# A change to a kernel

A Trainium2 kernel in Tile. Each change is traced through the code before it is run; then its result is given, and at the end why.

## The inputs

From the reference program:

~~~python
D_MODEL = 2048
BATCH = 1
SEQ = 256
DEPTH = 1
GDN_HEADS = D_MODEL // 256
GDN_HEAD_DIM = 128
GDN_WIDTH = GDN_HEADS * GDN_HEAD_DIM
CONV_WIDTH = 4
CHUNK = 64
DSA_HEADS = D_MODEL // 256
DSA_HEAD_DIM = 128
DSA_WIDTH = DSA_HEADS * DSA_HEAD_DIM
IDX_HEADS = D_MODEL // 256
IDX_HEAD_DIM = 64
TOPK_MAX = 256
Q_BLOCK = 128
REL_BUCKETS = 32
REL_MAX_DIST = 128
D_FF = -(-8 * D_MODEL // (3 * 256)) * 256
DEEPNORM_ALPHA = (2 * DEPTH) ** 0.25
DEEPNORM_BETA = (8 * DEPTH) ** -0.25
LN_EPS = 1e-5
RMS_EPS = 1e-6
SPLIT_SIZES = (
    3 * GDN_WIDTH,
    GDN_HEADS,
    GDN_HEADS,
    GDN_WIDTH,
    DSA_WIDTH, DSA_WIDTH, DSA_WIDTH,
    IDX_HEADS * IDX_HEAD_DIM,
    IDX_HEAD_DIM,
    IDX_HEADS,
    D_MODEL,
    D_MODEL,
)
D_IN = sum(SPLIT_SIZES)
kernel_name = 'hybrid_gdn_dsa_deepnorm_block'
_drawn_inputs = setup_inputs
def setup_inputs(seed: int = 0) -> dict:
    key = jax.random.key(seed)
    ks = jax.random.split(key, 16)
    f32 = jnp.float32
    def nrm(k, shape, scale):
        return jax.random.normal(k, shape, f32) * scale
    x = nrm(ks[0], (BATCH, SEQ, D_MODEL), 1.0)
    rel_bias = nrm(ks[1], (REL_BUCKETS, DSA_HEADS), 0.5)
    w_in = nrm(ks[2], (DEPTH, D_MODEL, D_IN), D_MODEL ** -0.5)
    conv_w = nrm(ks[3], (DEPTH, CONV_WIDTH, 3 * GDN_WIDTH), CONV_WIDTH ** -0.5)
    a_log = jnp.log(jax.random.uniform(ks[4], (DEPTH, GDN_HEADS), f32, 1.0, 16.0))
    dt = jnp.exp(jax.random.uniform(ks[5], (DEPTH, GDN_HEADS), f32, math.log(1e-3), math.log(1e-1)))
    dt_bias = dt + jnp.log(-jnp.expm1(-dt))
    gdn_norm_w = 1.0 + nrm(ks[6], (DEPTH, GDN_HEAD_DIM), 0.02)
    w_branch_a = nrm(ks[7], (DEPTH, GDN_WIDTH, D_MODEL), GDN_WIDTH ** -0.5)
    w_branch_b = nrm(ks[8], (DEPTH, DSA_WIDTH, D_MODEL), DSA_WIDTH ** -0.5)
    w_out = nrm(ks[9], (DEPTH, D_MODEL, D_MODEL), DEEPNORM_BETA * D_MODEL ** -0.5)
    ln1_g = 1.0 + nrm(ks[10], (DEPTH, D_MODEL), 0.02)
    ln1_b = nrm(ks[11], (DEPTH, D_MODEL), 0.02)
    w_ffn_in = nrm(ks[12], (DEPTH, D_MODEL, 2 * D_FF), D_MODEL ** -0.5)
    w_ffn_out = nrm(ks[13], (DEPTH, D_FF, D_MODEL), DEEPNORM_BETA * D_FF ** -0.5)
    ln2_g = 1.0 + nrm(ks[14], (DEPTH, D_MODEL), 0.02)
    ln2_b = nrm(ks[15], (DEPTH, D_MODEL), 0.02)
    return {'x': x, 'rel_bias': rel_bias, 'w_in': w_in, 'conv_w': conv_w, 'a_log': a_log,
            'dt_bias': dt_bias, 'gdn_norm_w': gdn_norm_w, 'w_branch_a': w_branch_a,
            'w_branch_b': w_branch_b, 'w_out': w_out, 'ln1_g': ln1_g, 'ln1_b': ln1_b,
            'w_ffn_in': w_ffn_in, 'w_ffn_out': w_ffn_out, 'ln2_g': ln2_g, 'ln2_b': ln2_b}
def setup_inputs(seed=0):
    import zlib
    import numpy as np
    out = dict(_drawn_inputs(seed))
    spreads = {}
    factors = {'gdn_norm_w': 23.3,
     'ln1_g': 2.751,
     'ln1_b': 2.789,
     'ln2_g': 21.509,
     'ln2_b': 21.274,
     'rel_bias': 6.121}
    for name, (base, spread) in spreads.items():
        noise = np.random.default_rng([zlib.crc32(name.encode()), seed]).standard_normal(out[name].shape)
        drawn = base * np.exp(spread * noise) if base else spread * noise
        out[name] = __import__('jax').numpy.asarray(drawn.astype(out[name].dtype))
    for name, factor in factors.items():
        out[name] = (out[name] * factor).astype(out[name].dtype)
    return out
~~~

## The kernel

This version passes the check below. Parts that the changes do not touch are left out, as marked.

~~~python
import math
from contextlib import ExitStack
import concourse.bass as bass
import concourse.tile as tile
from concourse import mybir
from concourse._compat import with_exitstack
F32 = mybir.dt.float32
F32R = mybir.dt.float32r
U32 = mybir.dt.uint32
AF = mybir.ActivationFunctionType
OP = mybir.AluOpType
AX = mybir.AxisListType
PSUM = bass.MemoryType.PSUM
DRAM = bass.MemoryType.DRAM
P = 128
S = 256
D = 2048
KT = D // P
H = 8
NTB = S // P
D_FF = 5632
FT = D_FF // P
ALPHA = 2.0 ** 0.25
LN_EPS = 1e-5
RMS_EPS = 1e-6
HD_SCALE = 128 ** -0.5
BIG = 1e30
TAKEN = -3e38
TOPK = 64
LEAD = 70
LN1_AHEAD = ((20, 20, 20), (38, 32, 22))
X1T_WAIT = ((5, 1, 1, 1), (6, 1, 2, 2))
INV_WAIT = 6
VT_WAIT = 6
WQ = ((3, 5, 7, 9, 10, 12, 13, 16, 17, 19), (3, 5, 7, 8, 10, 12, 13, 16))
GQ = ((2, 4, 6),) * 4
OQ = (2, 4, 6)
WALL = sorted({*WQ[0], *WQ[1]})
FQ = ((4, 6), *[(2, 4, 6)] * 9)
OUT_AT = (8, 9, 10)
LN2_LOAD = (5, 7, 9, 11)
FETCH = (6, 8, 11, 14, 15, 18)
HELD = 4
N_WARM = 9
C_ID, C_TRI, C_ONE, C_M1, C_M2, C_M3, C_LV, C_SH = 0, 128, 256, 384, 512, 640, 768, 960
C_N = 1088
@with_exitstack
def block_kernel(ctx: ExitStack, tc: tile.TileContext, xT, x, cpack, onehot, relb, convw, alog, dtb, gnw,
                 ws, wws, win, wgt, wba, wbb, woa, wob, wfi, wfg, wfo, ln1g, ln1b, ln2g, ln2b, out):
    nc = tc.nc
    cst = ctx.enter_context(tc.tile_pool(name="cst", bufs=1, side="left"))
    wp = ctx.enter_context(tc.tile_pool(name="wp", bufs=4, side="left"))
    sm = ctx.enter_context(tc.tile_pool(name="sm", bufs=1, side="left"))
    acc = ctx.enter_context(tc.tile_pool(name="acc", bufs=4, space=PSUM))
    aux = ctx.enter_context(tc.tile_pool(name="aux", bufs=4, space=PSUM))
    dr = ctx.enter_context(tc.tile_pool(name="dr", bufs=1, space=DRAM))
    def ps_aux():
        return aux.tile([P, 512], F32, name="aux", tag="aux")
    def ps_acc():
        return acc.tile([P, 512], F32, name="acc", tag="acc")
    ident = cst.tile([P, P], F32, name="ident")
    ctx.enter_context(tc.manual_schedule(engines={mybir.EngineType.PE, mybir.EngineType.SP}))
    def chunk(src, pool=None, lead=LEAD):
        n = src.shape[1]
        pool = pool or wp
        with tc.high_priority(offset=lead):
            raw = wp.tile([P, n], F32, name="raw", tag="raw")
            nc.sync.dma_start(raw, src)
            hi = pool.tile([P, n], F32R, name="hi", tag="hi")
            nc.scalar.copy(hi, raw)
            lo = pool.tile([P, n], F32R, name="lo", tag="lo")
            nc.vector.tensor_sub(lo, raw, hi.bitcast(F32))
        return hi, lo
    chains = []
    done = {}
    clock = [0]
    def start(gen, at_once=False):
        chains.append([gen, clock[0] + (next(gen) if at_once else 0)])
    def tick():
        clock[0] += 1
        for ch in list(chains):
            wait = ch[1]
            if isinstance(wait, str):
                if wait not in done or done[wait] >= clock[0]:
                    continue
            elif wait > clock[0]:
                continue
            try:
                n = next(ch[0])
            except StopIteration:
                chains.remove(ch)
                continue
            ch[1] = n if isinstance(n, str) else clock[0] + n
    def event(name):
        done[name] = clock[0]
    def finish():
        while chains:
            tick()
    def ws_mm(pss, hi, lo, k0, kn, rh, rl, ncol):
        per = hi.shape[1] // (ncol * P)
        hv = hi.rearrange("p (k c) -> p k c", k=per)
        lv = lo.rearrange("p (k c) -> p k c", k=per)
        for kk in range(per):
            k = k0 + kk
            for c in range(ncol):
                o = pss[c // 2][:, (c % 2) * S:(c % 2 + 1) * S]
                wh = hv[:, kk, c * P:(c + 1) * P]
                wl = lv[:, kk, c * P:(c + 1) * P]
                nc.tensor.matmul(o, wh, rh[:, k, :], start=(k == 0 and c % 2 == 0), stop=False,
                                 skip_group_check=True)
                nc.tensor.matmul(o, wh, rl[:, k, :], start=False, stop=False, skip_group_check=True)
                nc.tensor.matmul(o, wl, rh[:, k, :], start=False, stop=(k == kn - 1),
                                 skip_group_check=True)
    def group_ws(srcs):
        pss = [ps_acc(), ps_acc()]
        for ci, src in enumerate(srcs):
            hi, lo = chunk(src)
            hv = hi.rearrange("p (k c) -> p k c", k=4)
            lv = lo.rearrange("p (k c) -> p k c", k=4)
            for kk in range(4):
                k = 4 * ci + kk
                cs = [slice(c * P, (c + 1) * P) for c in range(2)]
                for c in range(2):
                    nc.tensor.matmul(pss[c], hv[:, kk, cs[c]], X2[k // 4][:, k % 4], start=(k == 0), stop=False,
                                     skip_group_check=True)
                for c in range(2):
                    nc.tensor.matmul(pss[c][:, :S], lv[:, kk, cs[c]], xh[:, k, :], start=False, stop=(k == KT - 1),
                                     skip_group_check=True)
            tick()
        return pss
    def join(dst, ps):
        t = p1.tile([P, S], F32, name="half2", tag="half2", bufs=2)
        nc.scalar.copy(t, ps[:, S:])
        nc.vector.tensor_add(dst, ps[:, :S], t)
    def xs_mm(ps, hi, lo, ci, n, lh, ll, tb):
        hv = hi.rearrange("p (k c) -> p k c", k=2)
        lv = lo.rearrange("p (k c) -> p k c", k=2)
        for kk in range(2):
            k = 2 * ci + kk
            xh = lh[:, k, tb * P:(tb + 1) * P]
            xl = ll[:, k, tb * P:(tb + 1) * P]
            nc.tensor.matmul(ps, xh, hv[:, kk], start=(k == 0), stop=False)
            nc.tensor.matmul(ps, xh, lv[:, kk], start=False, stop=False)
            nc.tensor.matmul(ps, xl, hv[:, kk], start=False, stop=(k == 2 * n - 1))
    def block_xs(srcs, lh, ll, ps=ps_acc):
        pss = [ps(), ps()]
        for ci, src in enumerate(srcs):
            hi, lo = chunk(src)
            for tb in range(NTB):
                xs_mm(pss[tb], hi, lo, ci, len(srcs), lh, ll, tb)
            tick()
        return pss
    def block_xs_stag(srcs, lh, ll, extra, after):
        pss = [ps_acc(), ps_acc()]
        n = len(srcs)
        held = []
        for ci, src in enumerate(srcs):
            hi, lo = chunk(src, extra if n - 8 <= ci < n - 4 else None)
            xs_mm(pss[0], hi, lo, ci, n, lh, ll, 0)
            if ci < n - 8:
                xs_mm(pss[1], hi, lo, ci, n, lh, ll, 1)
            else:
                held.append((ci, hi, lo))
            tick()
        after(0, pss[0])
        for ci, hi, lo in held:
            xs_mm(pss[1], hi, lo, ci, n, lh, ll, 1)
            tick()
        after(1, pss[1])
    def split(hi, lo, src):
        nc.scalar.copy(hi, src)
        nc.vector.tensor_sub(lo, src, hi.bitcast(F32))
    def bc(ap, shape):
        return ap.to_broadcast(shape)
    def mm3(o, sh, sl, hi, lo, first, last):
        nc.tensor.matmul(o, sh, hi, start=first, stop=False)
        nc.tensor.matmul(o, sh, lo, start=False, stop=False)
        nc.tensor.matmul(o, sl, hi, start=False, stop=last)
    def pair_chunks(src, q, pool=None):
        return [chunk(src[2 * q + j], pool) for j in range(2)]
    def plain(bank, cks, sh, sl, q, j, n, tb, last):
        k = 2 * q + (j + n) % 2
        ts = slice(tb * P, tb * P + P)
        hi, lo = cks[j]
        cs = slice(n * 512, (n + 1) * 512)
        mm3(bank[2 * tb + n], sh[:, k, ts], sl[:, k, ts], hi[:, cs], lo[:, cs], q == 0 and j == 0, last and j == 1)
    def plain_pair(bank, src, sh, sl, q, last):
        cks = pair_chunks(src, q)
        for j in range(2):
            for n in range(2):
                for tb in range(NTB):
                    plain(bank, cks, sh, sl, q, j, n, tb, last)
            tick()
    def seven_pair(bank, wbank, src, sh, sl, q, form, home, first, last):
        with tc.high_priority(offset=LEAD):
            ra = home("wraw")
            nc.sync.dma_start(ra, src[2 * q])
            rb = wp.tile([P, 1024], F32, name="raw", tag="raw")
            nc.sync.dma_start(rb, src[2 * q + 1])
            form = form(q)
            def parts(v, hi, lo):
                nc.scalar.copy(hi, v)
                nc.vector.tensor_sub(lo, v, hi.bitcast(F32))
                return [(hi[:, i:i + 512], lo[:, i:i + 512]) for i in range(0, v.shape[1], 512)]
            def chunk_parts(v):
                n = v.shape[1]
                return parts(v, *(wp.tile([P, n], F32R, name=t, tag=t) for t in ("hi", "lo")))
            b11, b22 = chunk_parts(ra)
            b21, = chunk_parts(rb[:, :512])
            t13 = home("wt")
            nc.vector.tensor_tensor(t13.rearrange("p (a n) -> p a n", a=2), ra.rearrange("p (a n) -> p a n", a=2),
                                    bc(rb[:, None, 512:], [P, 2, 512]), op=OP.add)
            t24 = home("wt")
            nc.vector.tensor_add(t24[:, :512], t13[:, :512], ra[:, 512:])
            nc.vector.tensor_add(t24[:, 512:], t24[:, :512], rb[:, :512])
            t1, t3 = parts(t13, home("thi"), home("tlo"))
            t2, t4 = parts(t24, home("thi"), home("tlo"))
        ka, kb = 2 * q, 2 * q + 1
        t0, t1s = slice(0, P), slice(P, S)
        mm3(wbank[0], sh[:, ka, t0], sl[:, ka, t0], *b11, first, last)
        mm3(bank[1], *form(3), *b22, False, False)
        mm3(bank[0], sh[:, kb, t0], sl[:, kb, t0], *b21, False, False)
        tick()
        mm3(wbank[3], *form(0), *t1, first, last)
        mm3(wbank[2], *form(2), *t3, first, last)
        mm3(wbank[1], *form(1), *t2, first, last)
        mm3(bank[2], sh[:, kb, t1s], sl[:, kb, t1s], *t4, False, False)
        tick()
    def forms(g, a1, a2, b1, b2):
        nc.vector.tensor_sub(g[0], a2, b2)
        nc.vector.tensor_sub(g[1], a1, g[0])
        nc.vector.tensor_sub(g[2], a2, a1)
        nc.vector.tensor_sub(g[3], b1, g[1])
    padp = ctx.enter_context(tc.tile_pool(name="padp", bufs=1, side="right"))
    pad = padp.tile([P, 24], F32, name="pad")
    nc.vector.memset(pad, 0.0)
    pads = sm.tile([P, 16], F32, name="pads")
    nc.vector.memset(pads, 0.0)
    xs_ = ExitStack()
    xpool = xs_.enter_context(tc.tile_pool(name="xp", bufs=1, side="right"))
    X2 = [xpool.tile([P, KT // 4, 2, S], F32R, name=f"X2_{i}") for i in range(4)]
    XH = [t[:, :, 0] for t in X2]
    XL = [t[:, :, 1] for t in X2]
    class KV:
        def __init__(self, tiles):
            self.t = tiles
        def __getitem__(self, idx):
            p, k, r = idx
            return self.t[k // 4][p, k % 4, r]
    xh, xl = KV(XH), KV(XL)
    rp = ctx.enter_context(tc.tile_pool(name="rp", bufs=1, side="left", reuse_waits="tile"))
    ph1 = ExitStack()
    p1 = ph1.enter_context(tc.tile_pool(name="p1", bufs=1, side="left"))
    def T(name, shape, dtype=F32, tag=None):
        return p1.tile(shape, dtype, name=name, tag=tag or name)
    s_kT, s_qT = (rp.tile([P, H, S], F32, name=n, tag=f"x1_{tb}") for tb, n in enumerate(("s_kT", "s_qT")))
    s_vT = T("s_vT", [P, H, S])
    s_rv = T("s_rv", [P, NTB, H, P])
    s_mn = T("s_mn", [P, NTB, H, P])
    s_u = T("s_u", [P, NTB * H, P])
    s_t = T("s_t", [P, NTB * H, P])
    s_in = T("s_in", [P, NTB, H, P])
    s_bm = T("s_bm", [P, H, S])
    s_e = T("s_e", [P, 2, H, P])
    s_ak = T("s_ak", [P, 1024])
    s_sq = T("s_sq", [P, 1024])
    oh_ = T("oh_", [P, H, S], F32R)
    ol_ = T("ol_", [P, H, S], F32R)
    mnv = s_mn.rearrange("p a h d -> p (a h) d")
    kbv = s_t.rearrange("p (h t) d -> p h (t d)", h=H)
# ... lines 271 to 276 left out
    def C(o, n=P, p=P):
        return cp[:p, o - P:o - P + n]
    def t16(name):
        return T(name, [P, NTB, H])
    bidx = [0]
    def w_in_block():
        b = bidx[0]
        bidx[0] += 1
        return [win[b, i] for i in range(8)]
    gidx = [0]
    def groups(chain, ev, *args):
        for c in (0, 2):
            b = gidx[0]
            gidx[0] += 1
            start(chain(c, group_ws([wws[b, k] for k in range(4)]), ev if c else None, *args))
    def join_chain(c, pss, ev, dst, free=None):
        if free:
            yield free
        for i, ps in enumerate(pss):
            join(dst[:, c + i], ps)
        if ev:
            event(ev)
    def need(*names):
        for n in names:
            assert n in done, n
# ... lines 302 to 305 left out
    warm = sm.tile([P, 1], F32, name="warm")
# ... lines 307 to 318 left out
        for j, src in enumerate(parts):
# ... lines 320 to 341 left out
    d_tab = dr.tile([16, H, 384], F32, name="d_tab")
# ... lines 343 to 347 left out
    def rsqrt(dst, src, n):
        nc.gpsimd.tensor_tensor(dst, src, n, op=OP.pow)
    def taps(y, src, c):
        nc.scalar.activation(y, src, AF.Copy, scale=cw[:, c, 3:4])
        for j in (1, 2, 3):
            nc.vector.scalar_tensor_tensor(y[:, j:], src[:, :S - j], cw[:, c, 3 - j:4 - j], y[:, j:],
                                           op0=OP.mult, op1=OP.add)
    def conv_first(dst, pss):
        for i in range(4):
            taps(dst[:, i, :], pss[i // 2][:, (i % 2) * S:(i % 2 + 1) * S], 8 + i)
        nc.scalar.activation(dst[:, 0:4], dst[:, 0:4], AF.Silu)
    def conv_chain(c, pss, ev, dst, c0):
        pres = []
        for ps in pss:
            pre = p1.tile([P, S], F32, name="pre", tag="pre", bufs=2)
# ... lines 363 to 371 left out
    def v4(a):
        return a.rearrange("p (h j) -> p h j", h=4)
    def quad(fn, ps=ps_aux):
        a = ps()
        for i in range(4):
            fn(a[:, i * P:(i + 1) * P], i)
        return a
# ... lines 379 to 384 left out
        for tb in range(NTB):
# ... lines 386 to 427 left out
        for tb in range(NTB):
# ... lines 429 to 440 left out
    def sumsq_q(h0):
        sq = s_ak.rearrange("p (h t) -> p h t", h=4)
        nc.scalar.activation(sq, s_qT[:, h0:h0 + 4], AF.Square)
        yield 3
        for tb in range(NTB):
            a = quad(lambda o, i: nc.tensor.transpose(o, sq[:, i, tb * P:(tb + 1) * P], ident))
            nc.vector.tensor_reduce(ssq[:, tb, h0:h0 + 4, None], v4(a), axis=AX.X, op=OP.add)
    rk2, rk, nb, nbe, rkb = t16("rk2"), t16("rk"), t16("nb"), t16("nbe"), t16("rkb")
    rq2, rq, fo = t16("rq2"), t16("rq"), t16("fo")
    d_m = dr.tile([4, NTB * H, 32, 32], F32, name="d_m")
    d_x = dr.tile([4, NTB * H, 32, 32], F32, name="d_x")
    def merge(b):
        n = P // (2 * b)
        hi = (64, P) if n == 1 else (0, P)
# ... lines 455 to 505 left out
        for tb in range(NTB):
            for hh in range(2):
                def gram(o, i):
                    kk = s_kT[:, hh * 4 + i, tb * P:(tb + 1) * P]
                    nc.tensor.matmul(o, kk, kk, start=True, stop=True)
# ... lines 511 to 572 left out
        for tb in range(NTB):
# ... lines 574 to 585 left out
    def heads4(fn):
        for hh in range(2):
            a = quad(lambda o, i: fn(o, hh * 4 + i))
            yield v4(a), slice(hh * 4, hh * 4 + 4)
    def mm1(o, l, r):
        nc.tensor.matmul(o, l, r, start=True, stop=True)
# ... lines 592 to 628 left out
        for tb in range(NTB):
# ... lines 630 to 639 left out
    def index_chain():
        yield "qi"
        yield 1
        for tb in range(NTB):
# ... lines 644 to 646 left out
            for g0 in range(0, H, 2 * nh):
# ... lines 648 to 653 left out
                for odd in range(2):
                    rel = p1.tile([P, 512], F32, name="rel", tag="rel", bufs=2)
# ... lines 656 to 685 left out
    lg = {0: s_e[:, 0], 1: s_bm}
    def attend_chain():
# ... lines 688 to 691 left out
        for tb in range(NTB):
            ns = P * (tb + 1)
            nh = 512 // ns
            L = lg[tb]
# ... lines 696 to 716 left out
        yield 4
        for a, hs in heads4(lambda o, h: nc.tensor.transpose(o, lg[0][:, h, :], ident)):
            nc.scalar.copy(pt0[:, hs], a)
        yield 1
        for q in range(4):
            a = quad(lambda o, i: nc.tensor.transpose(o, lg[1][:, q * 2 + i // 2, (i % 2) * P:(i % 2 + 1) * P], ident))
            dst = pt1[:, q * 4:q * 4 + 4].rearrange("p h d -> p (h d)")
            if q % 2:
# ... lines 725 to 731 left out
        for tb in range(NTB):
            for hh in range(2):
                def pv(o, i):
                    h = hh * 4 + i
                    for kb in range(tb + 1):
                        nc.tensor.matmul(o, vb[:, kb, h * P:(h + 1) * P], pt0[:, h] if tb == 0 else pt1[:, h * 2 + kb],
                                         start=(kb == 0), stop=(kb == tb))
                a = quad(pv)
                hs = slice(hh * 4, hh * 4 + 4)
                split(oh_[:, hs, tb * P:(tb + 1) * P], ol_[:, hs, tb * P:(tb + 1) * P], v4(a))
            yield 1
        event("ob")
    zt = s_rv.rearrange("p a h d -> p a (h d)")
    def out_gate_chain():
        yield "z"
        nc.scalar.activation(s_rv, s_rv, AF.Silu)
        for tb in range(NTB):
            for h in range(H):
                nc.vector.scalar_tensor_tensor(so[:, tb, h], so[:, tb, h], fo[:, tb, h:h + 1], s_rv[:, tb, h],
                                               op0=OP.mult, op1=OP.mult)
                if h % 4 == 3:
# ... lines 753 to 755 left out
        for tb in range(NTB):
            for a, hs in heads4(lambda o, h: nc.tensor.transpose(o, so[:, tb, h, :], ident)):
                oh, ol = (t[:, hs, tb * P:(tb + 1) * P] for t in (oh_, ol_))
                nc.scalar.activation(oh, a, AF.Copy, scale=gnw_t[:, 0:1])
                nc.vector.scalar_tensor_tensor(ol, a, gnw_t[:, 0:1], oh.bitcast(F32), op0=OP.mult, op1=OP.subtract)
            yield 1
        event("oa")
    for ch in (gates_chain, key_chain, query_chain, value_chain, index_chain, attend_chain, out_gate_chain):
        start(ch())
    conv_first(s_kT, pss)
    event("kc0")
    for dst, h0, c0, ev in ((s_kT, 4, 12, "kc1"), (s_qT, 0, 0, "qc0"), (s_qT, 4, 4, "qc1"),
                            (s_vT, 0, 16, "vc0"), (s_vT, 4, 20, "vc1")):
        groups(conv_chain, ev, dst[:, h0:h0 + 4], c0)
    groups(join_chain, "qi", qiT)
    def token_block(dst, j, *free):
        pss = block_xs(w_in_block(), xh, xl)
        need(*free)
        for tb, ps in enumerate(pss):
            nc.scalar.copy(dst[:, tb, j * 512:(j + 1) * 512], ps)
    groups(join_chain, None, qbT[:, :4], "vt")
    groups(join_chain, None, qbT[:, 4:])
    groups(join_chain, None, kbv[:, :4], "inv")
    groups(join_chain, "kb", kbv[:, 4:], "inv")
    gates_home, gates_form = {}, {}
    def gates_buffers():
        for tag, dtype, old in (("wraw", F32, "s_e"), ("wt", F32, "s_bm"), ("thi", F32R, "s_in"), ("tlo", F32R, "s_u")):
            gates_home[tag] = [0, T("g_" + tag, [P, 2, 1024], dtype, tag=old)]
        for q, old in ((4, "s_ak"), (6, "s_sq")):
            t = T(f"g_form{q}", [P, 2, 4, P], F32R, tag=old)
            gates_form[q] = t[:, 0], t[:, 1]
        gates_form[2] = [p1.tile([P, 4, P], F32R, name="g_form2", tag="rel", bufs=2) for _ in range(2)]
    def home(tag):
        e = gates_home[tag]
        e[0] += 1
        return e[1][:, e[0] % 2]
    def forms_chain(room):
        for q in (2, 4, 6):
            yield 1
            x_form(q, gates_form[q], room[:, :512], room[:, 512:])
    def x_form(q, dst, x32, g):
        x32 = x32.rearrange("p (k t) -> p k t", k=2)
        g = g.rearrange("p (i t) -> p i t", i=4)
        ks = slice(2 * q % 4, 2 * q % 4 + 2)
        nc.vector.tensor_add(x32, XH[q // 2][:, ks].bitcast(F32), XL[q // 2][:, ks].bitcast(F32))
        forms([g[:, j] for j in range(4)], x32[:, 0, :P], x32[:, 0, P:], x32[:, 1, :P], x32[:, 1, P:])
        split(*dst, g)
    def sums_chain(v, wbank):
        p1_, n6, n7, n5 = wbank
        nc.scalar.copy(v[0], p1_)
        nc.scalar.copy(v[2], n6)
        nc.vector.tensor_sub(v[2], v[2], p1_)
        nc.vector.tensor_add(v[1], n5, v[2])
        yield 1
        nc.vector.tensor_add(v[2], v[2], n7)
        nc.vector.tensor_add(v[3], n5, v[2])
    def x_group(src, sevens, std, shared, form_of, home, sums, at={}):
        bank = [std() for _ in range(4)]
        for q in range(KT // 2):
            if q in at:
                at[q]()
            if q in sevens:
                if q == sevens[0]:
                    wbank = [shared() for _ in range(4)]
                seven_pair(bank, wbank, src, xh, xl, q, lambda q: lambda f: [t[:, f] for t in form_of[q]], home,
                           q == sevens[0], q == sevens[-1])
                if q == sevens[-1]:
                    start(sums(wbank))
            else:
                plain_pair(bank, src, xh, xl, q, q == KT // 2 - 1)
        return bank
    def gate_group(dst, i):
        c0 = i % 2 * 1024
        v = [dst[tb][:, c0 + n * 512:c0 + n * 512 + 512] for tb in range(NTB) for n in range(2)]
        std, shared = (ps_aux, ps_acc) if i % 2 else (ps_acc, ps_aux)
        bank = x_group(wgt[i], GQ[i], std, shared, gates_form, home, lambda wbank: sums_chain(v, wbank))
        for j in range(4):
            nc.vector.tensor_tensor(v[j], bank[j], v[j], op=OP.subtract if j == 2 else OP.add)
            nc.scalar.activation(v[j], v[j], AF.Sigmoid)
    def rows(t):
        return t.rearrange("p h t -> p (h t)")
    def transposed_split(src, j, tb):
        a = quad(lambda o, i: nc.tensor.transpose(o, src[tb][:, (j * 4 + i) * P:(j * 4 + i + 1) * P], ident))
        split(XH[j][:, :, tb * P:(tb + 1) * P], XL[j][:, :, tb * P:(tb + 1) * P], v4(a))
    def merged_chain(j):
        yield 1 if j < 3 else 2
        for tb in range(NTB):
            with tc.high_priority(offset=LEAD):
                transposed_split(ga, j, tb)
            yield 1
        if 2 * j in OQ:
            yield 1
            room = s_mn.rearrange("p a h d -> p (a h d)")
            x_form(2 * j, gates_form[2 * j], room[:, :512], room[:, 512:1024])
    gb = [rows(s_vT), rows(kbv)]
    token_block(vb, 0, "v1")
    token_block(vb, 1)
    event("vb")
    token_block(zt, 0)
    token_block(zt, 1)
    event("z")
    ga = [rows(s_kT), rows(s_qT)]
    need("lg", "ob", "o", "mask")
    gates_buffers()
    start(forms_chain(gb[1][:, 1024:]))
    for i in range(2):
        gate_group(gb, i)
    for j in range(4):
        js = slice(j * 512, (j + 1) * 512)
        for tb, ps in enumerate(block_xs([wbb[j, k] for k in range(4)], oh_, ol_, ps_aux if j == 3 else ps_acc)):
            nc.vector.tensor_mul(gb[tb][:, js], ps, gb[tb][:, js])
    event("bb")
    for i in range(2):
        gate_group(ga, 2 + i)
    need("oa")
    for j in range(4):
        js = slice(j * 512, (j + 1) * 512)
        for tb, ps in enumerate(block_xs([wba[j, k] for k in range(4)], oh_, ol_, ps_aux if j == 3 else ps_acc)):
            gv = ga[tb][:, js]
            with tc.high_priority(offset=LEAD if j == 3 else 0):
                nc.vector.tensor_mul(gv, ps, gv)
                nc.vector.tensor_add(gv, gv, gb[tb][:, js])
        start(merged_chain(j))
    x1 = [None, None]
    stats = {}
    def out_block(tb, g, n):
        j = 2 * g + n
        return x1[tb][:, j * 512:(j + 1) * 512]
    def seven_chain(g, wbank, m):
        p1_, n6, n7, n5 = wbank
        v11, v12, v21, v22 = (out_block(tb, g, n) for tb in range(NTB) for n in range(2))
        def scaled(v, other, op=OP.add):
            nc.vector.scalar_tensor_tensor(v, v, ALPHA, other, op0=OP.mult, op1=op)
        nc.scalar.copy(m, n6)
        scaled(v11, p1_)
        nc.vector.tensor_sub(m, m, p1_)
        yield 1
        scaled(v12, n5)
        scaled(v22, n5)
        yield 1
        nc.vector.tensor_add(v12, v12, m)
        nc.vector.tensor_add(m, m, n7)
        yield 1
        scaled(v21, m, OP.subtract)
        nc.vector.tensor_add(v22, v22, m)
    def add_out(tb, g, n, ps):
        v = out_block(tb, g, n)
        nc.vector.tensor_add(v, v, ps)
        if 2 * g + n == 0:
            stats[tb] = sm.tile([P, 4, 6], F32, name="stats", tag="stats", bufs=2)
        nc.vector.bn_stats(stats[tb][:, 2 * g + n, :], v)
    def load_x():
        for tb in range(NTB):
            x1[tb] = rp.tile([P, D], F32, name=f"x1_{tb}", tag=f"x1_{tb}")
            nc.gpsimd.dma_start(x1[tb], x[:, tb, :])
    bank = x_group(woa, OQ, ps_acc, ps_aux, gates_form, home,
                   lambda wbank: seven_chain(0, wbank, s_rv[:, 0].rearrange("p h d -> p (h d)")[:, :512]), {2: load_x})
    finish()
    for tb in range(NTB):
        for n in range(2):
            add_out(tb, 0, n, bank[2 * tb + n])
    ph1.close()
    d_x1 = dr.tile([NTB, P, D], F32, name="d_x1")
    fh = ExitStack()
    hp_ = fh.enter_context(tc.tile_pool(name="hp", bufs=1, side="left", reuse_waits="tile"))
    hH, hL = [None] * (FT // 4), [None] * (FT // 4)
    def h_tile(pool, i):
        hH[i], hL[i] = (pool.tile([P, 4, S], F32R, name=f"{hl}{i}", tag=f"{hl}{i}") for hl in ("hH", "hL"))
    d_h = dr.tile([FT // 4, 2, P, 1024], F32, name="d_h")
    def passing():
        return [hp_.tile([P, 4, S], F32R, name="pass", tag=f"{hl}0") for hl in ("hH", "hL")]
    def put_out(i, hl):
        for j, t in enumerate(hl):
            nc.gpsimd.dma_start(d_h[i, j], t.rearrange("p k t -> p (k t)").bitcast(F32))
    def fetch(i, j):
        t = (hH, hL)[j][i]
        nc.sync.dma_start(t.rearrange("p k t -> p (k t)").bitcast(F32), d_h[i, j])
# ... lines 933 to 936 left out
    gp = l1.enter_context(tc.tile_pool(name="gp1", bufs=1, side="left", reuse_waits="tile"))
    ex = l1.enter_context(tc.tile_pool(name="ex1", bufs=4, side="left", reuse_waits="tile"))
    hv = sm.tile([P, 1], F32, name="hv")
    nc.gpsimd.memset(hv, -0.5)
    def ln_load(pool, gsrc, bsrc):
        gt = pool.tile([P, D], F32, name="lng")
        bt = pool.tile([P, D], F32, name="lnb")
        nc.gpsimd.dma_start(gt, bass.AP(tensor=gsrc.tensor, offset=gsrc.offset, ap=[[0, P], [1, D]]))
        nc.gpsimd.dma_start(bt, bass.AP(tensor=bsrc.tensor, offset=bsrc.offset, ap=[[0, P], [1, D]]))
        return gt, bt
    def add_res(tb, j, ps):
        v = x1[tb][:, j * 512:(j + 1) * 512]
        nc.vector.scalar_tensor_tensor(v, v, ALPHA, ps, op0=OP.mult, op1=OP.add)
        nc.vector.bn_stats(stats[tb][:, j, :], v)
    def ln(tb, gt, bt, after, ahead=(0, 0, 0)):
        def first(j):
            v = x1[tb][:, j * 512:(j + 1) * 512]
            nc.vector.scalar_tensor_tensor(v, v, mv[:, 0:1], gt[:, j * 512:(j + 1) * 512],
                                           op0=OP.subtract, op1=OP.mult)
        def second(j):
            v = x1[tb][:, j * 512:(j + 1) * 512]
            nc.vector.scalar_tensor_tensor(v, v, rs, bt[:, j * 512:(j + 1) * 512], op0=OP.mult, op1=OP.add)
            after(j, v)
        with tc.high_priority(offset=ahead[0]):
            mv = sm.tile([P, 2], F32, name="mv", tag="mv", bufs=2)
            nc.vector.bn_aggr(mv, stats[tb].rearrange("p a b -> p (a b)"))
            ve = sm.tile([P, 1], F32, name="ve", tag="ve", bufs=2)
            nc.vector.tensor_scalar(ve, mv[:, 1:2], LN_EPS, None, op0=OP.add)
            rs = sm.tile([P, 1], F32, name="rs", tag="rs", bufs=2)
            rsqrt(rs, ve, hv)
            first(0)
        with tc.high_priority(offset=ahead[1]):
            second(0)
        with tc.high_priority(offset=ahead[2]):
            for j in (1, 2, 3):
                first(j)
                second(j)
    g1, b1 = ln_load(gp, ln1g, ln1b)
    for tb, ps in enumerate(block_xs([wob[0, i] for i in range(8)], xh, xl, ps_aux)):
        add_res(tb, 2, ps)
    def x1T_chain(tb):
        for j in range(4):
            yield X1T_WAIT[tb][j]
            with tc.high_priority(offset=3 * LEAD):
                transposed_split(x1, j, tb)
        if tb:
            event("x1")
    def wo_last(tb, ps):
        ahead = LN1_AHEAD[tb]
        with tc.high_priority(offset=ahead[0]):
            add_res(tb, 3, ps)
        ln(tb, g1, b1, lambda j, v: None, ahead)
        start(x1T_chain(tb))
    block_xs_stag([wob[1, i] for i in range(8)], xh, xl, ex, wo_last)
    fp = xs_.enter_context(tc.tile_pool(name="fp", bufs=1, side="right", reuse_waits="tile"))
    for tag, shape, dtype, n in (("v", [P, 512], F32, 4), ("fg", [P, 2, 4, P], F32, 1),
                                 ("gs", [P, 2, 2, 4, P], F32R, 1)):
        fp.tile(shape, dtype, name=tag, tag=tag, bufs=n)
    def fv():
        return fp.tile([P, 512], F32, name="v", tag="v", bufs=4)
    def gated(tb, ps):
        pv = ps.rearrange("p (f two c) -> p f two c", two=2, c=P)
        sg = fv()[:, :2 * P].rearrange("p (f c) -> p f c", f=2)
        nc.scalar.activation(sg, pv[:, :, 0, :], AF.Silu)
        nc.vector.tensor_mul(sg, pv[:, :, 1, :], sg)
        return sg
    def h_chain(j, tb, sg, ps):
        yield 2
        a = ps()
        for i in range(2):
            nc.tensor.transpose(a[:, i * P:(i + 1) * P], sg[:, i, :], ident)
        ts = slice(tb * P, tb * P + P)
        fs = slice(2 * j, 2 * j + 2)
        split(h_first[0][:, fs, ts], h_first[1][:, fs, ts], a[:, :2 * P].rearrange("p (k t) -> p k t", k=2))
        if j and tb:
            put_out(OUT_AT[2], h_first)
# ... lines 1013 to 1015 left out
    hp2 = fh.enter_context(tc.tile_pool(name="hp2", bufs=1, side="left", reuse_waits="tile"))
# ... lines 1017 to 1019 left out
    for tag, dtype, i in (("wraw", F32, 7), ("wt", F32, 8), ("thi", F32R, 9), ("tlo", F32R, 10)):
        f_home[tag] = [0, [hp2.tile([P, 1024], dtype, name=f"f_{tag}", tag=f"{hl}{i}") for hl in ("hH", "hL")]]
    def fhome(tag):
        e = f_home[tag]
        e[0] += 1
        return e[1][e[0] % 2]
    f_form = {}
    def f_forms_chain():
        yield "x1"
        for tb in range(NTB):
            yield 2
            nc.sync.dma_start(d_x1[tb], x1[tb])
        t = [rp.tile([P, 2, 2, 4, P], F32R, name="f_form", tag=f"x1_{tb}") for tb in range(NTB)]
        for i, q in enumerate((4, 2, 6)):
            yield 1
            f_form[q] = t[i // 2][:, i % 2, 0], t[i // 2][:, i % 2, 1]
            x_form(q, f_form[q], fv(), fv())
    start(f_forms_chain())
    for tb, ps in enumerate(block_xs([wfi[1, k] for k in range(8)], xh, xl)):
        start(h_chain(1, tb, gated(tb, ps), ps_acc))
    d_g = dr.tile([len(WALL), P, 1024], F32, name="d_g")
    def hidden_chain(i, bank, v, std):
        for tb in range(NTB):
# ... lines 1043 to 1046 left out
        for tb in range(NTB):
# ... lines 1048 to 1053 left out
        with tc.high_priority(offset=LEAD // 2):
            for tb in range(NTB):
                nc.scalar.copy(hq[tb], a[tb])
        at = OUT_AT[i - 1] if i < 3 else i - 3
# ... lines 1058 to 1060 left out
        for tb in range(NTB):
# ... lines 1062 to 1065 left out
        ps = [p for p in (2 * at, 2 * at + 1) if p in WALL]
        if ps:
            def pv(t, j):
                t = t.rearrange("p (q two t) -> p q two t", two=2, t=P)
                return t[:, slice(ps[0] % 2, ps[-1] % 2 + 1), j]
            n = len(ps)
            g = fp.tile([P, 2, 4, P], F32, name="fg", tag="fg", bufs=1)[:, :n]
            gi = [g[:, :, j] for j in range(4)]
            forms(gi, pv(hq[0], 0), pv(hq[1], 0), pv(hq[0], 1), pv(hq[1], 1))
            gs = fp.tile([P, 2, 2, 4, P], F32R, name="gs", tag="gs", bufs=1)[:, :n]
            split(gs[:, :, 0], gs[:, :, 1], g)
            for j, p in enumerate(ps):
                nc.gpsimd.dma_start(d_g[WALL.index(p)], gs[:, j].rearrange("p a b t -> p (a b t)").bitcast(F32))
    NG = FT // 4 - 1
    for i in range(1, NG + 1):
        std, shared = (ps_aux, ps_acc) if i % 2 else (ps_acc, ps_aux)
        sums = []
        def places():
            sums.extend(fv() for _ in range(4))
            return sums
        bank = x_group(wfg[i - 1], FQ[i - 1], std, shared, f_form, fhome, lambda wbank: sums_chain(places(), wbank))
        if i == NG:
            h_tile(hp2, 7)
        start(hidden_chain(i, bank, sums, std), at_once=True)
    hh_, hl_ = KV(hH), KV(hL)
    wq = mp_ = None
    def wq_tile(tag):
        return wq.tile([P, 1024], F32 if tag in ("wt", "wraw") else F32R, name=tag, tag=tag,
                       bufs=2 if tag in ("wt", "wraw") else 3)
    def streamed(q):
        gt = wq_tile("gt")
        nc.sync.dma_start(gt.bitcast(F32), d_g[WALL.index(q)])
        gt = gt.rearrange("p (a b t) -> p a b t", a=2, b=4)
        return lambda i: (gt[:, 0, i], gt[:, 1, i])
    wqs = ExitStack()
    def group(g, ps_std, ps_w, n):
        nonlocal wq, mp_
        bank = [ps_std() for _ in range(4)]
        for q in range(n):
            if not g and q == 2:
# ... lines 1106 to 1108 left out
                for tb in range(NTB):
                    x1[tb] = rp.tile([P, D], F32, name=f"x1_{tb}", tag=f"x1_{tb}")
                xs_.close()
                mp_ = fh.enter_context(tc.tile_pool(name="mp", bufs=1, side="right", reuse_waits="tile"))
                wq = wqs.enter_context(tc.tile_pool(name="wq", bufs=2, side="left", reuse_waits="tile"))
                for tag in ("tlo", "thi", "wt", "gt", "wraw"):
                    wq_tile(tag)
            if q == WQ[g][0]:
                wbank = [ps_w() for _ in range(4)]
            if g and q in LN2_LOAD:
                ln2_load(LN2_LOAD.index(q))
            if not g and q in FETCH:
                fetch(OUT_AT[0] + FETCH.index(q) // 2, FETCH.index(q) % 2)
            if not g and 15 <= q < 19:
                c, tb = divmod(q - 15, 2)
                cs = slice(c * 1024, c * 1024 + 1024)
                nc.sync.dma_start(x1[tb][:, cs], d_x1[tb, :, cs])
            if q in WQ[g]:
                seven_pair(bank, wbank, wfo[g], hh_, hl_, q, streamed, wq_tile, q == WQ[g][0], q == WQ[g][-1])
                if q == WQ[g][-1]:
                    start(seven_chain(g, wbank, mp_.tile([P, 512], F32, name="wm", tag="wm")))
            else:
                plain_pair(bank, wfo[g], hh_, hl_, q, q == FT // 2 - 1)
        return bank
    ln2_t = []
    def ln2_load(i):
        src = (ln2g, ln2b)[i // 2]
        ln2_t.append(hp_.tile([P, 1024], F32, name=f"ln2_{i}", tag=("hH0", "hL0", "hH1", "hL1")[i]))
        nc.gpsimd.dma_start(ln2_t[i], bass.AP(tensor=src.tensor, offset=src.offset + i % 2 * 1024, ap=[[0, P], [1, 1024]]))
    bank = group(0, ps_aux, ps_acc, FT // 2)
    assert not chains
    for tb in range(NTB):
        for n in range(2):
            add_out(tb, 0, n, bank[2 * tb + n])
    bank = group(1, ps_acc, ps_aux, FT // 2 - HELD)
    wqs.close()
    ex2 = fh.enter_context(tc.tile_pool(name="ex2", bufs=4, side="left", reuse_waits="tile"))
    held = []
    for q in range(FT // 2 - HELD, FT // 2):
        cks = pair_chunks(wfo[1], q, ex2 if q < FT // 2 - HELD // 2 else None)
        for j in range(2):
            for n in range(2):
                plain(bank, cks, hh_, hl_, q, j, n, 0, q == FT // 2 - 1)
            tick()
        held.append((q, cks))
    finish()
    class Halves:
        def __init__(self, *tiles):
            self.t = tiles
        def __getitem__(self, idx):
            i = idx[1].start
            return self.t[i // 1024][:, i % 1024:i % 1024 + 512]
    def ln2(tb):
        ln(tb, Halves(*ln2_t[:2]), Halves(*ln2_t[2:]), lambda j, v: (nc.sync if j % 2 else nc.scalar).dma_start(
            out[tb * P:(tb + 1) * P, j * 512:(j + 1) * 512], v))
    for n in range(2):
        add_out(0, 1, n, bank[n])
    ln2(0)
    for n in range(2):
        for q, cks in held:
            for j in range(2):
                plain(bank, cks, hh_, hl_, q, j, n, 1, q == FT // 2 - 1)
        add_out(1, 1, n, bank[2 + n])
    ln2(1)
# ... lines 1173 to 1197 left out
def _arrays(i):
    import numpy as np
    def ca(a):
        return np.ascontiguousarray(a)
    x = np.asarray(i["x"])[0]
    w = np.asarray(i["w_in"])[0]
    def tiled(m, kt, ncol=512):
        k, n = m.shape
        return ca(m.reshape(k // (kt * P), kt, P, n // ncol, ncol).transpose(3, 0, 2, 1, 4)
                  .reshape(n // ncol, k // (kt * P), P, kt * ncol))
    def paired(m):
        kt, ng = m.shape[0] // P, m.shape[1] // 1024
        v = m.reshape(kt // 2, 2, P, ng, 2, 512)
        c = [np.stack([v[:, j, :, :, 0], v[:, 1 - j, :, :, 1]], axis=3) for j in range(2)]
        v = np.stack(c, axis=1)
        return ca(v.transpose(3, 0, 1, 2, 4, 5).reshape(ng, kt, P, 1024))
    o = dict(qkv=0, a=3072, b=3080, z=3088, qb=4112, kb=5136, vb=6160, qi=7184, ki=7696, wi=7760, ga=7768, gb=9816)
    small = np.concatenate([w[:, o["ki"]:o["ki"] + 64], w[:, o["wi"]:o["wi"] + 8], w[:, o["a"]:o["a"] + 8],
                            w[:, o["b"]:o["b"] + 8], np.zeros((D, 40), w.dtype)], axis=1)
    seq = [(1024, 1024), (0, 1024), (2048, 1024), (o["qi"], 512), (o["qb"], 1024), (o["kb"], 1024),
           (o["vb"], 1024), (o["z"], 1024)]
    wi = np.concatenate([w[:, s:s + n] for s, n in seq], axis=1)
    fm = slice(512, 1024 * 5 + 512)
    tm = np.concatenate([wi[:, :512], wi[:, fm.stop:]], axis=1)
    wf = np.asarray(i["w_ffn_in"])[0]
    wf0 = ca(wf.reshape(D, 2, FT, P)[:, :, :4].transpose(0, 2, 1, 3).reshape(D, 1024))
    wf1 = ca(wf.reshape(D, 2, FT // 4, 512)[:, :, 1:].transpose(0, 2, 1, 3).reshape(D, 2 * D_FF - 1024))
    c, oh = _consts()
    cw = np.asarray(i["conv_w"])[0]
    return {
        "xT": ca(x.T.reshape(KT, P, S).transpose(1, 0, 2)),
        "x": ca(x.reshape(NTB, P, D).transpose(1, 0, 2)),
        "cpack": c,
        "onehot": oh,
        "relb": ca(np.asarray(i["rel_bias"])),
        "convw": ca(cw.T.reshape(24, P, 4).transpose(1, 0, 2)),
        "alog": ca(np.broadcast_to(np.asarray(i["a_log"]), (P, H))),
        "dtb": ca(np.broadcast_to(np.asarray(i["dt_bias"]), (P, H))),
        "gnw": ca(np.asarray(i["gdn_norm_w"]).reshape(P, 1)),
        "ws": tiled(small, 4, P)[0],
        "wws": tiled(wi[:, fm], 4, 256),
        "win": tiled(tm, 2),
        "wgt": paired(np.concatenate([w[:, o["gb"]:o["gb"] + 2048], w[:, o["ga"]:o["ga"] + 2048]], axis=1)),
        "wba": tiled(np.asarray(i["w_branch_a"])[0], 2),
        "wbb": tiled(np.asarray(i["w_branch_b"])[0], 2),
        "woa": paired(np.asarray(i["w_out"])[0][:, :1024])[0],
        "wob": tiled(np.asarray(i["w_out"])[0][:, 1024:], 2),
        "wfi": tiled(wf0, 2),
        "wfg": paired(wf1),
        "wfo": paired(np.asarray(i["w_ffn_out"])[0].reshape(FT // 4, 512, D)[[*range(3, FT // 4), 1, 2, 0]].reshape(D_FF, D)),
        "ln1g": ca(np.asarray(i["ln1_g"])[0]),
        "ln1b": ca(np.asarray(i["ln1_b"])[0]),
        "ln2g": ca(np.asarray(i["ln2_g"])[0]),
        "ln2b": ca(np.asarray(i["ln2_b"])[0]),
    }
def kernel(**inputs):
# ... lines 1254 to 1256 left out
    from concourse.bass_utils import run_bass_kernel_spmd as _run
    nc = _bacc.Bacc("TRN2", target_bir_lowering=False, num_devices=1)
    arrays, args = {}, []
    for name, a in _arrays(inputs).items():
        arrays[f"in_{name}_dram"] = a
        args.append(nc.dram_tensor(f"in_{name}_dram", a.shape, mybir.dt.from_np(a.dtype), kind="ExternalInput").ap())
    args.append(nc.dram_tensor("out_0_dram", (S, D), F32, kind="ExternalOutput").ap())
# ... lines 1264 to 1268 left out
~~~

## The check

Each version is built for the chip and then run in the instruction-level simulator with its race detector on. The run must end, and the outputs must be finite and agree with the reference within bounds. A version can fail by a data race, a semaphore race, a deadlock, NaN or inf, wrong values, a read of memory that it has not written, or a refusal by the build. The simulator fills memory that was never written with NaN and refuses most reads of bytes that still belong to an earlier tile. Tile gives a tile its slot at its first write; tiles of one tag take their slots in the order in which the code first writes them, while other ready work may be reordered; a deadlock over slots is found when the kernel is built.

## Change 1, to the kernel above

~~~diff
--- before.py
+++ after.py
@@ -33,7 +33,10 @@
 INV_WAIT = 6
 VT_WAIT = 6
 WQ = ((3, 5, 7, 9, 10, 12, 13, 16, 17, 19), (3, 5, 7, 8, 10, 12, 13, 16))
-GQ = ((2, 4, 6),) * 4
+GQ = ((2, 4, 6),) * 2 + ((0, 2, 4, 6),) * 2
+GO = (range(8),) * 2 + ((1, 3, 2, 4, 5, 0, 6, 7), (1, 0, 3, 2, 5, 4, 6, 7))
+ZQ = (2, 4, 6)
+ZO = (0, 1, 3, 5, 2, 4, 6, 7)
 OQ = (2, 4, 6)
 WALL = sorted({*WQ[0], *WQ[1]})
 FQ = ((4, 6), *[(2, 4, 6)] * 9)
@@ -46,7 +49,7 @@
 C_N = 1088
 @with_exitstack
 def block_kernel(ctx: ExitStack, tc: tile.TileContext, xT, x, cpack, onehot, relb, convw, alog, dtb, gnw,
-                 ws, wws, win, wgt, wba, wbb, woa, wob, wfi, wfg, wfo, ln1g, ln1b, ln2g, ln2b, out):
+                 ws, wws, win, wz, wgt, wba, wbb, woa, wob, wfi, wfg, wfo, ln1g, ln1b, ln2g, ln2b, out):
     nc = tc.nc
     cst = ctx.enter_context(tc.tile_pool(name="cst", bufs=1, side="left"))
     wp = ctx.enter_context(tc.tile_pool(name="wp", bufs=4, side="left"))
@@ -178,18 +181,18 @@
         nc.tensor.matmul(o, sl, hi, start=False, stop=last)
     def pair_chunks(src, q, pool=None):
         return [chunk(src[2 * q + j], pool) for j in range(2)]
-    def plain(bank, cks, sh, sl, q, j, n, tb, last):
+    def plain(bank, cks, sh, sl, q, j, n, tb, last, first=False):
         k = 2 * q + (j + n) % 2
         ts = slice(tb * P, tb * P + P)
         hi, lo = cks[j]
         cs = slice(n * 512, (n + 1) * 512)
-        mm3(bank[2 * tb + n], sh[:, k, ts], sl[:, k, ts], hi[:, cs], lo[:, cs], q == 0 and j == 0, last and j == 1)
-    def plain_pair(bank, src, sh, sl, q, last):
+        mm3(bank[2 * tb + n], sh[:, k, ts], sl[:, k, ts], hi[:, cs], lo[:, cs], first and j == 0, last and j == 1)
+    def plain_pair(bank, src, sh, sl, q, first, last):
         cks = pair_chunks(src, q)
         for j in range(2):
             for n in range(2):
                 for tb in range(NTB):
-                    plain(bank, cks, sh, sl, q, j, n, tb, last)
+                    plain(bank, cks, sh, sl, q, j, n, tb, last, first)
             tick()
     def seven_pair(bank, wbank, src, sh, sl, q, form, home, first, last):
         with tc.high_priority(offset=LEAD):
@@ -778,19 +781,24 @@
     groups(join_chain, None, kbv[:, :4], "inv")
     groups(join_chain, "kb", kbv[:, 4:], "inv")
     gates_home, gates_form = {}, {}
-    def gates_buffers():
-        for tag, dtype, old in (("wraw", F32, "s_e"), ("wt", F32, "s_bm"), ("thi", F32R, "s_in"), ("tlo", F32R, "s_u")):
-            gates_home[tag] = [0, T("g_" + tag, [P, 2, 1024], dtype, tag=old)]
+    def rows_buffers():
+        for tag, dtype, old in (("wraw", F32, "s_vT"), ("wt", F32, "s_t")):
+            gates_home[tag] = [0, T("z_" + tag, [P, 2, 1024], dtype, tag=old)]
+        for i, tag in enumerate(("thi", "tlo")):
+            gates_home[tag] = [0, rp.tile([P, 2, 1024], F32R, name="z_" + tag, tag=f"x1_{i}")]
         for q, old in ((4, "s_ak"), (6, "s_sq")):
             t = T(f"g_form{q}", [P, 2, 4, P], F32R, tag=old)
             gates_form[q] = t[:, 0], t[:, 1]
         gates_form[2] = [p1.tile([P, 4, P], F32R, name="g_form2", tag="rel", bufs=2) for _ in range(2)]
+    def gates_buffers():
+        for tag, dtype, old in (("wraw", F32, "s_e"), ("wt", F32, "s_bm"), ("thi", F32R, "s_in"), ("tlo", F32R, "s_u")):
+            gates_home[tag] = [0, T("g_" + tag, [P, 2, 1024], dtype, tag=old)]
     def home(tag):
         e = gates_home[tag]
         e[0] += 1
         return e[1][:, e[0] % 2]
-    def forms_chain(room):
-        for q in (2, 4, 6):
+    def forms_chain(qs, room):
+        for q in qs:
             yield 1
             x_form(q, gates_form[q], room[:, :512], room[:, 512:])
     def x_form(q, dst, x32, g):
@@ -809,9 +817,11 @@
         yield 1
         nc.vector.tensor_add(v[2], v[2], n7)
         nc.vector.tensor_add(v[3], n5, v[2])
-    def x_group(src, sevens, std, shared, form_of, home, sums, at={}):
+    def x_group(src, sevens, std, shared, form_of, home, sums, at={}, order=range(KT // 2)):
         bank = [std() for _ in range(4)]
-        for q in range(KT // 2):
+        bank[1], bank[2] = bank[2], bank[1]
+        sevens = [q for q in order if q in sevens]
+        for q in order:
             if q in at:
                 at[q]()
             if q in sevens:
@@ -822,16 +832,22 @@
                 if q == sevens[-1]:
                     start(sums(wbank))
             else:
-                plain_pair(bank, src, xh, xl, q, q == KT // 2 - 1)
+                plain_pair(bank, src, xh, xl, q, q == order[0], q == order[-1])
         return bank
     def gate_group(dst, i):
         c0 = i % 2 * 1024
         v = [dst[tb][:, c0 + n * 512:c0 + n * 512 + 512] for tb in range(NTB) for n in range(2)]
-        std, shared = (ps_aux, ps_acc) if i % 2 else (ps_acc, ps_aux)
-        bank = x_group(wgt[i], GQ[i], std, shared, gates_form, home, lambda wbank: sums_chain(v, wbank))
+        std, shared = (ps_aux, ps_acc) if i in (0, 3) else (ps_acc, ps_aux)
+        bank = x_group(wgt[i], GQ[i], std, shared, gates_form, home, lambda wbank: sums_chain(v, wbank), order=GO[i])
         for j in range(4):
             nc.vector.tensor_tensor(v[j], bank[j], v[j], op=OP.subtract if j == 2 else OP.add)
             nc.scalar.activation(v[j], v[j], AF.Sigmoid)
+    def z_group():
+        v = [zt[:, tb, n * 512:(n + 1) * 512] for tb in range(NTB) for n in range(2)]
+        bank = x_group(wz, ZQ, ps_acc, ps_aux, gates_form, home, lambda wbank: sums_chain(v, wbank),
+                       {ZQ[0]: lambda: need("ob")}, ZO)
+        for j in range(4):
+            nc.vector.tensor_tensor(v[j], bank[j], v[j], op=OP.subtract if j == 2 else OP.add)
     def rows(t):
         return t.rearrange("p h t -> p (h t)")
     def transposed_split(src, j, tb):
@@ -847,22 +863,25 @@
             yield 1
             room = s_mn.rearrange("p a h d -> p (a h d)")
             x_form(2 * j, gates_form[2 * j], room[:, :512], room[:, 512:1024])
-    gb = [rows(s_vT), rows(kbv)]
     token_block(vb, 0, "v1")
     token_block(vb, 1)
     event("vb")
-    token_block(zt, 0)
-    token_block(zt, 1)
+    need("lg", "o", "mask")
+    rows_buffers()
+    start(forms_chain(ZQ, gates_home["wt"][1][:, 0]))
+    z_group()
     event("z")
-    ga = [rows(s_kT), rows(s_qT)]
-    need("lg", "ob", "o", "mask")
+    gb = [T(f"gb{tb}", [P, D], tag=t) for tb, t in enumerate(("s_vT", "s_t"))]
     gates_buffers()
-    start(forms_chain(gb[1][:, 1024:]))
     for i in range(2):
         gate_group(gb, i)
+    ga = [rp.tile([P, D], F32, name=f"ga{tb}", tag=f"x1_{tb}") for tb in range(NTB)]
+    late = T("g_form0", [P, 2, 4, P], F32R, tag="s_rv")
+    gates_form[0] = late[:, 0], late[:, 1]
+    start(forms_chain((0,), gates_home["wt"][1][:, 0]))
     for j in range(4):
         js = slice(j * 512, (j + 1) * 512)
-        for tb, ps in enumerate(block_xs([wbb[j, k] for k in range(4)], oh_, ol_, ps_aux if j == 3 else ps_acc)):
+        for tb, ps in enumerate(block_xs([wbb[j, k] for k in range(4)], oh_, ol_, ps_acc if j == 2 else ps_aux)):
             nc.vector.tensor_mul(gb[tb][:, js], ps, gb[tb][:, js])
     event("bb")
     for i in range(2):
@@ -909,7 +928,7 @@
             x1[tb] = rp.tile([P, D], F32, name=f"x1_{tb}", tag=f"x1_{tb}")
             nc.gpsimd.dma_start(x1[tb], x[:, tb, :])
     bank = x_group(woa, OQ, ps_acc, ps_aux, gates_form, home,
-                   lambda wbank: seven_chain(0, wbank, s_rv[:, 0].rearrange("p h d -> p (h d)")[:, :512]), {2: load_x})
+                   lambda wbank: seven_chain(0, wbank, mnv.rearrange("p t d -> p (t d)")[:, 1024:1536]), {2: load_x})
     finish()
     for tb in range(NTB):
         for n in range(2):
@@ -1128,7 +1147,7 @@
                 if q == WQ[g][-1]:
                     start(seven_chain(g, wbank, mp_.tile([P, 512], F32, name="wm", tag="wm")))
             else:
-                plain_pair(bank, wfo[g], hh_, hl_, q, q == FT // 2 - 1)
+                plain_pair(bank, wfo[g], hh_, hl_, q, q == 0, q == FT // 2 - 1)
         return bank
     ln2_t = []
     def ln2_load(i):
@@ -1236,7 +1255,8 @@
         "gnw": ca(np.asarray(i["gdn_norm_w"]).reshape(P, 1)),
         "ws": tiled(small, 4, P)[0],
         "wws": tiled(wi[:, fm], 4, 256),
-        "win": tiled(tm, 2),
+        "win": tiled(tm[:, :1536], 2),
+        "wz": paired(tm[:, 1536:])[0],
         "wgt": paired(np.concatenate([w[:, o["gb"]:o["gb"] + 2048], w[:, o["ga"]:o["ga"] + 2048]], axis=1)),
         "wba": tiled(np.asarray(i["w_branch_a"])[0], 2),
         "wbb": tiled(np.asarray(i["w_branch_b"])[0], 2),
~~~

### Trace

1. Hunks in order.
 - Constants: `GQ` gains q=0 for groups 2 and 3; `GO` and `ZO` are new orders, and `ZQ` names the sevens of z.
 - Signature: `wz` between `win` and `wgt`.
 - `plain`/`plain_pair`: the start flag comes from `first`.
 - `rows_buffers`: p1 tags s_vT, s_t, s_ak, s_sq, rel; rp tags x1_0, x1_1. `gates_buffers` keeps s_e, s_bm, s_in, s_u.
 - `forms_chain(qs, room)`.
 - `x_group`: swaps two bank names and takes `order`.
 - `gate_group`: PSUM pools chosen again. `z_group` is new and writes `zt` (s_rv).
 - Main line: the two z token blocks go; gb, ga and g_form0 become new tiles; the wbb pools change.
 - `woa`: scratch moves from s_rv to s_mn.
 - `group` passes `q == 0`; `_arrays` cuts `tm`.

2. Start flags: does every bank get its clear before anything else? ZO = (0,1,3,5,2,4,6,7): q=0 is plain, `first and j == 0` is true, and j=0 visits bank[0], bank[2], bank[1], bank[3]. Each is cleared once over its full 512 columns. GO[2] and GO[3] begin with 1, which is not in (0,2,4,6), so plain again. `seven_pair` passes False to `bank`, so it must never come first, and it does not. All orders end with 7, plain, so `last` closes all four banks. The Trainium skill's PSUM page says a matmul without first_mm adds only where the bit is set; here the clearing matmul precedes on the same queue, whose matmuls run in order. The flags hold.

3. The held loop calls `plain` without `first`, so it is False. It starts at q=18 of 22, and bank was opened at q=0 in `group(1)`, where `plain_pair(..., q == 0, ...)` gives True. WQ starts at 3 in both groups, so q=0 is plain there.

4. wbank: `sevens = [q for q in order if q in sevens]` gives [2,4,6] for z, [2,4,0,6] for group 2, [0,2,4,6] for group 3. `q == sevens[0]` opens, and all four wbanks get `first`; `q == sevens[-1]` is 6 each time, followed by q=7 with two ticks. The first tick runs `sums_chain` through `v[1]`, the second the rest. wbank is therefore read out before `x_group` returns. The value is right too: each q's seven products supply the same block product as the plain path, and the order of q does not alter a sum over k.

5. Swap: `bank[1], bank[2] = bank[2], bank[1]` renames before any write. Plain then writes the four allocated tiles in allocation order. Consumers index the same list, so content follows name.

6. PSUM occupancy, four acc and four aux.
 - z: std acc, shared aux from position 4.
 - Group 0: std aux, shared acc. z's acc banks are read by the four `tensor_tensor` of `z_group`, and its aux by sums.
 - Group 1: std acc, shared aux. Each pool was emptied by group 0's sums or final adds.
 - wbb: aux, aux, acc, aux, two tiles each.
 - Group 2: std acc, shared aux at position 2, after 4 ticks.
 - Group 3: std aux, shared acc at position 1; group 2's acc banks are already read.
 - wba j=0..2: acc, while `merged_chain` takes aux, which group 3's adds have released.
 No pool is asked for a fifth live tile by these lines.

7. Do chains ask for aux while all four are held? `attend_chain` uses `quad`, hence aux. `z_group` takes aux only at q=2, and `{ZQ[0]: lambda: need("ob")}` runs before `wbank` is made. Its last printed act is `event("ob")`, so that closes. During group 0 aux is std from tick 0; `out_gate_chain` then does Silu and multiplies into `so`, with no PSUM in the printed part. Its transposes write `oh_`, which wbb still reads as the "ob" result, so correct old values need them after "bb". The lines between are left out. After "bb", group 2 gives 4 ticks before its aux wbank, as before the change.

8. Asserts: `need("lg", "o", "mask")` now comes right after the vb blocks, 16 ticks earlier than the old place, and "ob" must come within the 8 ticks of q=0,1,3,5. The waits that decide this are in left-out parts of `index_chain`, `attend_chain` and `value_chain`. The printed tail of `attend_chain` after the transposes is one yield per tb, which fits 8 ticks. This stays unproved, but no printed line contradicts it.

9. Retagged buffers before "ob": which are written? `forms_chain` writes z_wt (s_t), rel, s_ak, s_sq at ticks 2 to 4 or so. `kbv` is the s_t view, filled by the "kb" joins, and "lg" is asserted. z_wraw, z_thi and z_tlo are first touched in `seven_pair`, after "ob" in code order; high priority cannot pass a tracked release. `attend_chain` visibly uses `s_e`, `s_bm`, vb, pt0, pt1; the homes of the last three are left out. s_e, s_bm, s_in and s_u are taken only by `gates_buffers`, after "z". Sizes: z_wraw and z_wt hold 2048 floats as s_vT and s_t do; z_thi matches s_kT.

10. Room: `gates_home["wt"][1][:, 0]` is [P,1024], cut into 512 and 512. `x_form` fills x32, then g, before reading them. `home("wt")` later returns half 1, then half 0; writes to half 0 wait by tracking on the same tile.

11. s_rv reuse: g_form0 is [P,2,4,P], 1024 floats in a 2048 slot. It is first written one tick into wbb. The last s_rv readers are the out gate multiplies, 16 of them in four batches after "z", and groups 0 and 1 give 32 ticks. `zt` is not named later, and the woa scratch has left s_rv. Could that new scratch clash? It is columns 1024:1536 of s_mn, while `merged_chain` uses 0:1024. Disjoint.

12. Forms lifetime: 2, 4, 6 are made once during z and read by z and the four gate groups. Only `merged_chain` rewrites them, from the merged activations, during wba and woa. Correct operands.

13. rp tags: s_kT, then z_thi, ga0, x1_0. ga0 is first written by group 2's sums, after z ended. `load_x` at woa q=2 follows 4 ticks; `merged_chain(3)` runs its transposes at ticks 3 and 4. All ga reads precede x1 in code.

14. Host side: the fm stop is 5632, so `tm` has 512+1024+1024 = 2560 columns. `tm[:, :1536]` gives 3 blocks, and `w_in_block` is called three times (first conv, vb, vb). `tm[:, 1536:]` is z, 1024 wide, `paired(...)[0]` is [16,128,1024], and q=7 reads 14 and 15. Dict order matches the signature. z results land as tb, n in `zt[:, tb, n*512:]`, with subtraction at j=2 as in the gates.

15. Weighing: every printed access has a prior writer and a tracked order. The riskiest new access is `x_form` into z_wt, s_ak and s_sq while attention is unfinished; for s_t it is closed by `need("lg", "o", "mask")`, with attention's hidden homes the remaining doubt, then the tick count of step 8. The forecast is a pass.

Verdict before the run: it passes the check (chance of passing: 79 in 100).

### Result

The version passed the check. It also gave the right result on a Trainium2 chip.

## Why change 1 passed

A near version deadlocked:

~~~text
DeadlockException: Deadlock detected!
Tile hi_5150 (needed by I-5151, InstTensorCopy from kernel.py::73) is waiting for a slot of tag 'hi' (without tag= or offset=, a tile's tag is its name) of pool 'wp' (bufs=4); all of that tag's slots are held by hi_5075, hi_5081, hi_5112, hi_5116.
Tile aux_5059 (needed by I-5060, InstMatmult from kernel.py::760) is waiting for a slot of tag 'aux' (without tag= or offset=, a tile's tag is its name) of pool 'aux' (bufs=4); all of that tag's slots are held by aux_5002, aux_5003, aux_5004, aux_5005.
[cut]
~~~

From that version to this one:

~~~diff
--- before.py
+++ after.py
@@ -35,5 +35,5 @@
 WQ = ((3, 5, 7, 9, 10, 12, 13, 16, 17, 19), (3, 5, 7, 8, 10, 12, 13, 16))
 GQ = ((2, 4, 6),) * 2 + ((0, 2, 4, 6),) * 2
-GO = (range(8),) * 2 + ((1, 0, 3, 2, 5, 4, 6, 7),) * 2
+GO = (range(8),) * 2 + ((1, 3, 2, 4, 5, 0, 6, 7), (1, 0, 3, 2, 5, 4, 6, 7))
 ZQ = (2, 4, 6)
 ZO = (0, 1, 3, 5, 2, 4, 6, 7)
@@ -877,7 +877,7 @@
         gate_group(gb, i)
     ga = [rp.tile([P, D], F32, name=f"ga{tb}", tag=f"x1_{tb}") for tb in range(NTB)]
-    late = T("late", [P, 2, 1024], F32R, tag="s_rv")
-    gates_form[0] = [late[:, 0, i * 512:(i + 1) * 512].rearrange("p (i t) -> p i t", i=4) for i in range(2)]
-    start(forms_chain((0,), late[:, 1].bitcast(F32)))
+    late = T("g_form0", [P, 2, 4, P], F32R, tag="s_rv")
+    gates_form[0] = late[:, 0], late[:, 1]
+    start(forms_chain((0,), gates_home["wt"][1][:, 0]))
     for j in range(4):
         js = slice(j * 512, (j + 1) * 512)
@@ -929,5 +929,5 @@
             nc.gpsimd.dma_start(x1[tb], x[:, tb, :])
     bank = x_group(woa, OQ, ps_acc, ps_aux, gates_form, home,
-                   lambda wbank: seven_chain(0, wbank, late[:, 1, :512].bitcast(F32)), {2: load_x})
+                   lambda wbank: seven_chain(0, wbank, mnv.rearrange("p t d -> p (t d)")[:, 1024:1536]), {2: load_x})
     finish()
     for tb in range(NTB):
~~~

The tightest place is `out_gate_chain`'s transposes after `event("bb")`. They take `aux` slots while group 2 also takes `aux` for `wbank`.

The near version ran `(1, 0, 3, 2, 5, 4, 6, 7)` in group 2. q=0 is a seven, so `wbank` was made after the two ticks of q=1. The message shows `aux_5002` to `aux_5005` holding all four slots and `aux_5059` waiting at `kernel.py::760`. By the line numbers printed with the kernel and the three lines that the first hunk adds, that is the `so` transpose in `out_gate_chain`. That wait fits tick 4, after `seven_pair`'s second batch has written the remaining wbanks.

PE keeps code order. The slots come free only when `sums_chain` reads them after q=6, whose matmuls sit behind the stalled transpose, hence the cycle. The `hi` wait is likely a consequence: matmuls stuck behind the transpose on PE no longer release chunks.

`(1, 3, 2, 4, 5, 0, 6, 7)` puts two plain pairs first, so four ticks pass before `wbank`, as with the earlier `range(8)` and `(2, 4, 6)`. The transposes then get their slots first.

The deciding rule comes from the code and the message: first writes of one tag follow code order, and a full tag must be released by something not queued behind the waiter.

The trace in hindsight. The forecast was right. Step 7 decided it: "group 2 gives 4 ticks before its aux wbank". Recounted, q=1 and q=3 give two ticks each. Step 11 is false in "first written one tick into wbb": `forms_chain` spends the first tick on `yield 1`, so `x_form` runs at the second, as step 9 counted for the same generator. Steps 7, 8 and 9 rested on left-out lines of the attention and output-gate chains, and step 14 on an unprinted first `w_in_block` call. The pass settles those doubts for this version: the asserts hold, the retagged buffers are free in time, and the out gate's transposes fit. The chip run was also right.

To carry over. When a reordered group takes all slots of a PSUM tag earlier, count the ticks before its first write and check that every background chain that uses that tag before the group's slots are released has placed its instructions by then, since in-order PE cannot free the slots from behind a stalled transpose.
